# A change to a kernel

A Trainium2 kernel in raw Bass. Each change is traced through the code before it is run; then its result is given, and at the end why.

## The inputs

From the reference program:

~~~python
D_MODEL = 1024
BATCH = 1
SEQ = 256
DEPTH = 1
CONV_DIM = 512
CONV_WIDTH = 31
CONV_GROUPS = 8
N_HEADS = 8
HEAD_DIM = 64
ATTN_DIM = N_HEADS * HEAD_DIM
Q_BLOCK = 128
N_EXPERTS = 64
TOP_K = 8
N_GROUPS = 8
TOPK_GROUPS = 4
EXPERT_DIM = 256
SHARED_DIM = 256
ROUTED_SCALE = 2.5
TOKEN_CHUNK_MAX = 1024
EPS = 1e-6
OFF_CONV = 0
OFF_Q = OFF_CONV + 2 * CONV_DIM
OFF_K = OFF_Q + ATTN_DIM
OFF_V = OFF_K + ATTN_DIM
OFF_F = OFF_V + ATTN_DIM
OFF_GC = OFF_F + N_HEADS
OFF_GA = OFF_GC + D_MODEL
IN_COLS = OFF_GA + D_MODEL
kernel_name = "hybrid_conformer_fox_moe_block"
_drawn_inputs = setup_inputs
def setup_inputs(seed: int = 0) -> dict:
    key = jax.random.key(seed)
    ks = jax.random.split(key, 24)
    L, D = DEPTH, D_MODEL
    f32 = jnp.float32
    def nrm(k, shape, scale):
        return jax.random.normal(k, shape, f32) * scale
    return {
        "x": nrm(ks[0], (BATCH, SEQ, D), 1.0),
        "c": nrm(ks[1], (BATCH, D), 1.0),
        "w_ada": nrm(ks[2], (L, D, 6 * D), 0.1 * D ** -0.5),
        "b_ada": nrm(ks[3], (L, 6 * D), 0.02),
        "norm1_g": 1.0 + nrm(ks[4], (L, D), 0.02),
        "w_in": nrm(ks[5], (L, D, IN_COLS), D ** -0.5),
        "w_dw": nrm(ks[6], (L, CONV_WIDTH, CONV_DIM), CONV_WIDTH ** -0.5),
        "b_dw": nrm(ks[7], (L, CONV_DIM), 0.02),
        "conv_gn_g": 1.0 + nrm(ks[8], (L, CONV_DIM), 0.02),
        "conv_gn_b": nrm(ks[9], (L, CONV_DIM), 0.02),
        "w_conv_out": nrm(ks[10], (L, CONV_DIM, D), CONV_DIM ** -0.5),
        "q_norm_g": 1.0 + nrm(ks[11], (L, HEAD_DIM), 0.02),
        "k_norm_g": 1.0 + nrm(ks[12], (L, HEAD_DIM), 0.02),
        "b_forget": 2.0 + nrm(ks[13], (L, N_HEADS), 0.1),
        "w_attn_out": nrm(ks[14], (L, ATTN_DIM, D), ATTN_DIM ** -0.5),
        "w_out": nrm(ks[15], (L, D, D), D ** -0.5),
        "norm2_g": 1.0 + nrm(ks[16], (L, D), 0.02),
        "w_router": nrm(ks[17], (L, D, N_EXPERTS), D ** -0.5),
        "router_bias": nrm(ks[18], (L, N_EXPERTS), 0.01),
        "w_experts_gate_up": nrm(ks[19], (L, N_EXPERTS, D, 2 * EXPERT_DIM), D ** -0.5),
        "w_experts_down": nrm(ks[20], (L, N_EXPERTS, EXPERT_DIM, D), EXPERT_DIM ** -0.5),
        "w_shared_gate_up": nrm(ks[21], (L, D, 2 * SHARED_DIM), D ** -0.5),
        "w_shared_down": nrm(ks[22], (L, SHARED_DIM, D), SHARED_DIM ** -0.5),
    }
def setup_inputs(seed=0):
    import zlib
    import numpy as np
    out = dict(_drawn_inputs(seed))
    spreads = {}
    factors = {'b_ada': 3.036,
     'norm1_g': 8.0,
     'w_dw': 2.863,
     'b_dw': 8.0,
     'conv_gn_g': 8.0,
     'conv_gn_b': 8.0,
     'q_norm_g': 8.0,
     'k_norm_g': 8.0,
     'b_forget': 8.0,
     'w_attn_out': 3.801,
     'norm2_g': 8.0,
     'router_bias': 6.606}
    for name, (base, spread) in spreads.items():
        noise = np.random.default_rng([zlib.crc32(name.encode()), seed]).standard_normal(out[name].shape)
        drawn = base * np.exp(spread * noise) if base else spread * noise
        out[name] = __import__('jax').numpy.asarray(drawn.astype(out[name].dtype))
    for name, factor in factors.items():
        out[name] = (out[name] * factor).astype(out[name].dtype)
    return out
~~~

## The kernel

This version passes the check below. Parts that the changes do not touch are left out, as marked.

~~~python
import concourse.bass as bass
from concourse import mybir
from contextlib import ExitStack
def hybrid_conformer_fox_moe_block(
    nc, x, c, w_ada, b_ada, norm1_g, w_in, w_dw, b_dw, conv_gn_g, conv_gn_b, w_conv_out, q_norm_g,
    k_norm_g, b_forget, w_attn_out, w_out, norm2_g, w_router, router_bias, w_experts_gate_up,
    w_experts_down, w_shared_gate_up, w_shared_down, out,
):
    fp32, fp32r, i32, bf16 = mybir.dt.float32, mybir.dt.float32r, mybir.dt.int32, mybir.dt.bfloat16
    ALU = mybir.AluOpType
    ACT = mybir.ActivationFunctionType
    AX = mybir.AxisListType.X
    PART = 128
    SEQ, D = x.shape[1], x.shape[2]
    TH = SEQ // PART
    KD = D // PART
    TAPS, CONV = w_dw.shape[1], w_dw.shape[2]
    KC = CONV // PART
    HEADS, HD = b_forget.shape[1], q_norm_g.shape[1]
    E, F = w_experts_gate_up.shape[1], w_experts_down.shape[2]
    KF = F // PART
    ATT = HEADS * HD
    OFF_Q = 2 * CONV
    OFF_F = OFF_Q + 3 * ATT
    OFF_G = OFF_F + HEADS
    GROUPS, EPG, TOPG, TOPK = 8, 8, 4, 8
    ROUTED_SCALE = 2.5
    EPS = 1e-6
    W = 512
    SLOTS = SEQ * TOPK
    PADDED = SLOTS + PART
    NW = 4
    CAND = 2 * E
    T_START, T_EXP = 2, 2 + CAND
    GU, DN = KD * 2 * F, KF * D
    SLOTW = GU + DN
    NBUF = 5
    BUFW = KD * W
    NEG = -1.0e30
    LOWEST = -87.0
    WHOLE = 8388608.0
    ctx = ExitStack()
    with ctx:
        def sb(name, shape, dt=fp32):
            return ctx.enter_context(nc.sbuf_tensor(name, shape, dt))
        def sem(name):
            return ctx.enter_context(nc.semaphore(name))
        with nc.sbuf_tensor("ring", [PART, 4 * SLOTW], fp32) as ring:
            pass
        with nc.sbuf_tensor("first_weights", [PART, (NW - 1) * SLOTW], fp32) as first_weights:
            with nc.sbuf_tensor("split", [PART, SLOTW], fp32r) as split:
                pass
        raw = sb("raw", [PART, NW * SLOTW])
        with ExitStack() as early:
            def sbe(name, shape, dt=fp32):
                return early.enter_context(nc.sbuf_tensor(name, shape, dt))
# ... lines 57 to 74 left out
        hT = sb("hT", [PART, KD, PART])
        aT = sb("aT", [PART, KF, PART])
        early_rest = sb("early_rest", [PART, 9 * PART])
        work = sb("work", [PART, KD * PADDED])
        xs = sb("xs", [PART, TH, D])
        gate2 = sb("gate2", [PART, D])
        SI = sb("SI", [PART, TH, PART])
        ST = sb("ST", [PART, SEQ], fp32r)
        iota = sb("iota", [PART, PADDED])
# ... lines 84 to 90 left out
        def view(t, at, n, k=None):
            v = t[:, at:at + n]
            return v if k is None else v.rearrange("p (k n) -> p k n", k=k)
        TAIL = NBUF * BUFW
        IN_SPLIT = TAIL - (NW - 1) * SLOTW
# ... lines 96 to 119 left out
        AU = view(misc, 0, 1024, KC)
        BU = view(misc, 1024, 1024, KC)
# ... lines 122 to 130 left out
        probT = view(work, 13184, 768, 2)
        h2T = view(work, 10368, 2048, KD)
        sq2 = view(work, 0, 2 * D, TH)
        shT = hT[:, 0:4, :].rearrange("p (m k) n -> p m (k n)", m=2)
        shg = hT[:, 4:8, :].rearrange("p (m k) n -> p m (k n)", m=2)
        r = {n: work[:, 3072 + 128 * i:3200 + 128 * i].rearrange("p (t e) -> p t e", t=TH)
             for i, n in enumerate(("z", "s", "b", "e", "m", "rep", "sel"))}
# ... lines 138 to 162 left out
        SS = split[:, 0:IN_SPLIT].rearrange("p (b t s) -> p b t s", b=2, t=TH)
        hs = work[:, :].rearrange("p (k s) -> p k s", k=KD)
        act = sg
        bank = [ctx.enter_context(nc.psum_tensor(f"bank{i}", [PART, W], fp32)) for i in range(8)]
        acc = bank[4:8]
        psU, psY, psM = bank[0], bank[1:3], bank[3]
        def cols(w, n):
            return w[0, :, n:n + W].rearrange("(k p) n -> p k n", p=PART)
# ... lines 171 to 180 left out
        (AOUT, COUT, WOUT, SHGU, SHD) = (21, 22, 23, 25, 26)
        MOD = [order.index(("mod", j)) for j in range(4)]
        ADA2 = [order.index(("ada", j)) for j in range(8)]
        UNIT_PIECE = [order.index(("in", u // 2)) for u in range(18)]
        def used_by():
            done = {"mod": lambda j: (mod_rows, j + 1), "in": lambda j: (unit_done, 2 * j + 2),
                    "ada": lambda j: (adac_ready, j + 1)}
            users = [done[kind](j) for kind, j in order]
            return users + [(ya_done, 4), (yc_done, 4), (mo_done, 3), (mo_done, 4), (sgu_done, 2), (shared_done, 1)]
        def piece(n):
            k, m = pieces[n].shape[1:]
            return view(ring, (n % NBUF) * BUFW, k * m, k)
        def w_gu(b):
            return view(raw, b * SLOTW, GU, KD)
        def w_dn(b):
            return view(raw, b * SLOTW + GU, DN, KF)
# ... lines 197 to 203 left out
        cst, pool_chain, sel_ready, aug_zero, iota_ready, pad_ready = map(sem, (
            "cst", "pool_chain", "sel_ready", "aug_zero", "iota_ready", "pad_ready"))
# ... lines 206 to 226 left out
        h2_ready, h2T_ps, h2T_ready, logit_done, sgu_done, shg_ready, shT_ready = map(sem, (
            "h2_ready", "h2T_ps", "h2T_ready", "logit_done", "sgu_done", "shg_ready", "shT_ready"))
        cnt_done, left_ready, tcol_ready, tally_ps, tally_in, tally_ready = map(sem, (
            "cnt_done", "left_ready", "tcol_ready", "tally_ps", "tally_in", "tally_ready"))
# ... lines 231 to 233 left out
        E_ready, m1_done, SS_ready, gather_ps, gather_out_act, gather_out_dve, tabs_ready = map(sem, (
            "E_ready", "m1_done", "SS_ready", "gather_ps", "gather_out_act", "gather_out_dve", "tabs_ready"))
        big_gu, trio_gu, big_dn, trio_dn, h2r_hi, h2r_lo = map(sem, (
            "big_gu", "trio_gu", "big_dn", "trio_dn", "h2r_hi", "h2r_lo"))
        hT_ready, silu_done, act_ready, t_done, aT_ready, si_ready, sit_done, st_ready = map(sem, (
            "hT_ready", "silu_done", "act_ready", "t_done", "aT_ready", "si_ready", "sit_done", "st_ready"))
        y_hi, y_lo, shared_done, all_done, fin_gated, fin_dve, fin_pool = map(sem, (
            "y_hi", "y_lo", "shared_done", "all_done", "fin_gated", "fin_dve", "fin_pool"))
        BIG, MID, SMALL = 1, 2, (0, 3)
        TRIO_COLS = [(MID, 0), (MID, 32), (SMALL[0], 64), (SMALL[1], 96)]
        TRIO_WINDOWS = [(MID, 0, 64), (SMALL[0], 64, 32), (SMALL[1], 96, 32)]
        def trio_rank(s, g, n_big, n_trio):
            return n_big + g if s == MID else n_big + n_trio + 2 * g + SMALL.index(s)
        def loop_counts(engine):
            n_trio = engine.value_load(tab[0:1, 0:1], min_val=2, max_val=19)
            n_big = engine.value_load(tab[0:1, 1:2], min_val=3, max_val=E - 1)
            return n_trio, n_big
        def window_of(engine, j):
            return engine.value_load(tab[0:1, bass.ds(j + T_START, 1)], min_val=0, max_val=SLOTS)
        def expert_of(engine, j):
            return engine.value_load(tab[0:1, bass.ds(j + T_EXP, 1)], min_val=0, max_val=E - 1)
        MOD_B = [1, 2, 3, 4]
        H1T_B = [5, 6, 7, 0]
        UNIT_B = [1, 2, 3, 4]
        UNITS = ["g", "g", "a", "a", "q", "q", "k", "k", "v", "v"] + ["m"] * 8
        S_B, PT_B, O_B, M_B = [0, 1, 3, 5], 2, 4, [6, 7]
        MEAN_B = [6, 5]
# ... lines 261 to 263 left out
        def _(sp):
            sp.dma_start(crow, c[0].rearrange("(k p) -> k p", p=PART)).then_inc(c_in, 16)
            sp.dma_start(bada[0:PART:32, :, :], b_ada[0].rearrange("(q k n) -> q k n", q=4, k=3)).then_inc(bada_in, 16)
            sp.dma_start(xs[:, :, :], x[0].rearrange("(t p) d -> p t d", p=PART)).then_inc(x_in, 16)
            users = used_by()
            for n in range(len(pieces)):
                if n >= NBUF:
                    sp.wait_ge(*users[n - NBUF])
                    sp.wait_ge(piece_in[n % NBUF], 16 * (n // NBUF))
                sp.dma_start(piece(n), pieces[n]).then_inc(piece_in[n % NBUF], 16)
            def load_gu(b, e):
                sp.dma_start(w_gu(b), w_experts_gate_up[0, bass.ds(e, 1), :, :].rearrange(
                    "o (p k) n -> p (o k) n", p=PART)).then_inc(gu_in[b], 16)
            def load_dn(b, e):
                sp.dma_start(w_dn(b), w_experts_down[0, bass.ds(e, 1), :, :].rearrange(
                    "o (p k) n -> p (o k) n", p=PART)).then_inc(dn_in[b], 16)
            sp.wait_ge(*users[COUT])
            sp.wait_ge(*users[WOUT])
            sp.wait_ge(*users[WOUT + 1])
            sp.wait_ge(tabs_ready, 1)
            e = expert_of(sp, 0)
            load_gu(BIG, e)
            load_dn(BIG, e)
            sp.wait_ge(tally_ready, 1)
            n_trio, n_big = loop_counts(sp)
            for s in (MID,) + SMALL:
                e = expert_of(sp, trio_rank(s, 0, n_big, n_trio))
                if s == SMALL[0]:
                    sp.wait_ge(*users[SHGU])
                    sp.wait_ge(*users[SHD])
                if s == SMALL[1]:
                    sp.wait_ge(gather_ps, 4 * KD)
                load_gu(s, e)
                load_dn(s, e)
            def load_big(g):
                e = expert_of(sp, g)
                sp.wait_ge(big_gu, g)
                load_gu(BIG, e)
                sp.wait_ge(big_dn, g)
                load_dn(BIG, e)
            with sp.Fori(1, n_trio) as g:
                load_big(g)
                es = [expert_of(sp, trio_rank(s, g, n_big, n_trio)) for s in (MID,) + SMALL]
                sp.wait_ge(trio_gu, g)
                for s, e in zip((MID,) + SMALL, es):
                    load_gu(s, e)
                sp.wait_ge(trio_dn, g)
                for s, e in zip((MID,) + SMALL, es):
                    load_dn(s, e)
            with sp.Fori(n_trio, n_big) as g:
                load_big(g)
            for t in range(TH):
                for n in range(2):
                    sp.wait_ge((fin_pool, fin_dve)[t], n + 1)
                    sp.dma_start(out[0, t * PART:(t + 1) * PART, n * W:(n + 1) * W],
                                 xs[:, t, n * W:(n + 1) * W]).then_inc(out_done, 16)
            sp.wait_ge(out_done, 16 * TH * 2)
        @block.gpsimd
        def _(pool):
            chain = [0]
            def link(ins):
                chain[0] += 1
                ins.then_inc(pool_chain, 1)
                pool.wait_ge(pool_chain, chain[0])
# ... lines 328 to 378 left out
            pool.iota(iota[:, :], pattern=[[1, PADDED]], base=0, channel_multiplier=0,
                      allow_small_or_imprecise_dtypes=True).then_inc(iota_ready, 1)
            pool.wait_ge(iota_ready, 1)
            pool.wait_ge(left_ready, 1)
# ... lines 383 to 391 left out
            link(pool.tensor_scalar(na, na, many[:, 1:2], other, ALU.max, ALU.max))
            pool.tensor_scalar(tab[0:1, 1:2], nb, 1.0, na, ALU.add, ALU.max).then_inc(tally_ready, 1)
            pool.wait_ge(SS_ready, 8)
            pool.wait_ge(tabs_ready, 1)
            pool.memset(hs[:, :, SLOTS:PADDED], 0.0).then_inc(pad_ready, 1)
            for i in range(2):
                pool.wait_ge(fin_gated, i + 1)
                xo = xs[:, 0, i * W:(i + 1) * W]
                pool.tensor_tensor(xo, xo, iota[:, i * W:(i + 1) * W], ALU.add).then_inc(fin_pool, 1)
        @block.scalar
        def _(a):
            chain = [0]
            def link(ins):
                chain[0] += 1
                ins.then_inc(act_chain, 1)
                a.wait_ge(act_chain, chain[0])
# ... lines 408 to 413 left out
            for i, g in enumerate((q_norm_g, k_norm_g)):
                for half in range(2):
                    a.dma_start(qkrow[i:i + 1, half * HD:(half + 1) * HD], g).then_inc(row_in, 16)
            a.dma_start(bf[:, :], b_forget[0].rearrange("(h o) -> h o", o=1)).then_inc(bf_in, 16)
            with nc.allow_non_contiguous_dma(reason="eight columns of w_in"):
# ... lines 419 to 433 left out
            def ada_out(j):
                dst = (gate1, shift2, G2, gate2[:, :])[j // 2][:, (j % 2) * W:(j % 2) * W + W]
                a.wait_ge(ada_done, j + 1)
                a.activation(dst, bank[ADA2_B[j]][:, :], ACT.Identity if j // 2 == 2 else ACT.Copy,
                             bias=1.0 if j // 2 == 2 else 0.0).then_inc(ada2_out, 1)
            for u, kind in enumerate(UNITS[:10]):
# ... lines 440 to 456 left out
                if u == 7:
                    a.wait_ge(fpart_done, 1)
                    a.activation(fpart, bank[5][:, 0:SEQ], ACT.Copy).then_inc(fpart_out, 1)
                if u in (1, 4, 5, 6, 7, 8, 9):
                    ada_out({1: 0, 4: 2, 5: 3, 6: 4, 7: 5, 8: 6, 9: 7}[u])
# ... lines 462 to 471 left out
            def gate_out(h):
                a.wait_ge(unit_done, 10 + h + 1)
                a.activation(gates[:, 2 * h:2 * h + 2, :], bank[M_B[h % 2]][:, :].rearrange("p (k n) -> p k n", k=2),
                             ACT.Copy).then_inc(unit_out_act, 1)
            def head_exp(h):
                a.wait_ge(max_done, 2 * h + 2)
                if h >= 2:
                    a.wait_ge(pT_done, h - 1)
                ps, o = bank[S_B[h % 4]], 6 if h % 2 == 0 else 10
                a.activation(prob[:, h % 2, 0:PART], ps[:, 0:PART], ACT.Exp, bias=st2[:, o:o + 1],
                             accum_out=st2[:, o + 2:o + 3])
                a.activation(prob[:, h % 2, PART:3 * PART], ps[:, PART:3 * PART], ACT.Exp, bias=st2[:, o + 1:o + 2],
                             accum_out=st2[:, o + 3:o + 4]).then_inc(exp_done, 1)
# ... lines 485 to 507 left out
            def exp_z(t):
                a.wait_ge(z_ready, t + 1)
                a.activation(r["e"][:, t], r["z"][:, t], ACT.Exp, scale=-1.0).then_inc(ez_ready, 1)
            def h2_hi(t):
                a.wait_ge(h2_ready, 2 * t + 2)
                a.activation(h2r[0][:, t, :], h2[:, t, :], ACT.Copy).then_inc(h2r_hi, 1)
            for t in range(TH):
                a.wait_ge(x1_ready, 2 * t + 2)
# ... lines 516 to 523 left out
                for i in range(2):
                    a.wait_ge(h2T_ps, 2 * t + i + 1)
                    a.activation(h2T[:, 4 * i:4 * i + 4, t * PART:(t + 1) * PART],
                                 bank[4 + 2 * t + i][:, :].rearrange("p (k n) -> p k n", k=4), ACT.Copy).then_inc(h2T_ready, 1)
            h2_hi(1)
            exp_z(1)
            a.wait_ge(sgu_done, 1)
            a.activation(shg, bank[1][:, :].rearrange("p (k n) -> p k n", k=2), ACT.Silu).then_inc(shg_ready, 1)
            a.wait_ge(tally_ps, 1)
            a.activation(many, bank[6][0:1, 0:3], ACT.Copy).then_inc(tally_in, 1)
            a.wait_ge(tabs_ready, 1)
            a.wait_ge(tally_ready, 1)
            n_trio, n_big = loop_counts(a)
            for i in range(0, 4 * KD, 2):
                a.wait_ge(gather_ps, i + 1)
                a.activation(hs[:, i % KD, (i // KD) * W:(i // KD) * W + W], bank[0][:, :], ACT.Copy).then_inc(gather_out_act, 1)
            a.wait_ge(gather_out_dve, 2 * KD)
            a.wait_ge(gather_out_act, 2 * KD)
            a.wait_ge(pad_ready, 1)
            def big_input(g):
                p = window_of(a, g)
                a.activation(hT[:, :, :], hs[:, :, bass.ds(p, PART)], ACT.Copy).then_inc(hT_ready, 1)
            def trio_input(g):
                for s, c, n in TRIO_WINDOWS:
                    p = window_of(a, trio_rank(s, g, n_big, n_trio))
                    ins = a.activation(hT[:, :, c:c + n], hs[:, :, bass.ds(p, n)], ACT.Copy)
                ins.then_inc(hT_ready, 1)
            def gate():
                a.activation(sg[:, :].rearrange("s (k f) -> s f k", k=KF), psU[:, 0:F].rearrange("s (f k) -> s f k", k=KF),
                             ACT.Silu).then_inc(silu_done, 1)
            def turned(i):
                a.wait_ge(t_done, i + 1)
                a.activation(aT[:, :, :], psM[:, 0:F].rearrange("p (k n) -> p k n", k=KF), ACT.Copy).then_inc(aT_ready, 1)
            def outputs(i, down, count):
                a.wait_ge(down, count)
                a.wait_ge(st_ready, i + 2)
                for n in range(2):
                    a.activation(y2[:, 0, n * W:(n + 1) * W], psY[n][:, :], ACT.Copy, scale=wcol[:, 0:1]).then_inc(y_hi, 1)
            big_input(0)
            with a.Fori(0, n_trio) as g:
                a.wait_ge(big_gu, g + 1)
                gate()
# ... lines 566 to 580 left out
        def _(v):
            chain = [0]
            def link(ins):
                chain[0] += 1
                ins.then_inc(dve_chain, 1)
                v.wait_ge(dve_chain, chain[0])
            def rstd(t=0, n=TH):
                v.tensor_scalar(st2[:, 2 + t:2 + t + n], st2[:, t:t + n], 1.0 / D, EPS, ALU.mult, ALU.add).then_inc(sqrt_in, 1)
            def rstd2(done, t=0, n=TH):
                ms, root, r0, e, r1 = (st2[:, c + t:c + t + n] for c in (2, 4, 6, 8, 14))
                v.wait_ge(sqrt_out, done)
                link(v.reciprocal(r0, root))
                link(v.tensor_tensor(e, r0, r0, ALU.mult))
                link(v.tensor_tensor(e, e, ms, ALU.mult))
                link(v.tensor_scalar(e, e, -0.5, 1.5, ALU.mult, ALU.add))
                link(v.tensor_tensor(r1, r0, e, ALU.mult))
# ... lines 597 to 624 left out
            def mod_row_out(j):
                v.wait_ge(mod_rows, j + 1)
                v.tensor_copy(mod_row[:, j, :], bank[MOD_B[j]][:, :]).then_inc(mod_rows_out, 1)
            def mod_column(j):
                ks = slice(4 * (j // 2), 4 * (j // 2) + 4)
                b = bank[MOD_B[j]]
                v.wait_ge(mod_cols, j + 1)
                if j % 2 == 0:
                    link(v.tensor_tensor(modt[:, ks], b[:, 0:4], g1col[:, ks], ALU.mult))
                    v.tensor_tensor(G1[:, ks], modt[:, ks], b_scale[:, ks], ALU.add).then_inc(mod_ready, 1)
                else:
                    v.tensor_tensor(shift1[:, ks], b[:, 0:4], b_shift[:, ks], ALU.add).then_inc(mod_ready, 1)
            def h1_out(i):
                v.wait_ge(mod_ready, i + 1)
                v.wait_ge(h1T_ps, i + 1)
                for kk in range(2):
                    k = 2 * i + kk
                    v.tensor_scalar(h1T[:, k, :], bank[H1T_B[i]][:, kk * SEQ:(kk + 1) * SEQ], G1[:, k:k + 1],
                                    shift1[:, k:k + 1], ALU.mult, ALU.add).then_inc(h1T_dve, 1)
# ... lines 644 to 656 left out
            def gated(u):
                v.wait_ge(unit_done, u + 1)
                v.wait_ge(unit_out_act, u - 1)
                k = 2 * (u - 2)
                v.tensor_tensor(upad[:, k:k + 2, TAPS - 1:TAPS - 1 + SEQ],
                                bank[UNIT_B[u % 4]][:, :].rearrange("p (k n) -> p k n", k=2),
                                gsig[:, k:k + 2, :], ALU.mult).then_inc(unit_out_dve, 1)
# ... lines 664 to 672 left out
            def taps(n):
                first, last = taps_done[0], min(taps_done[0] + n, TAPS)
                taps_done[0] = last
                if first == last:
                    return
                with v.Fori(first, last) as j:
                    for k in range(KC):
                        v.wait_ge(conv_step, (j - 1) * KC + k + 1)
                        v.scalar_tensor_tensor(cacc[:, k, :], upad[:, k, bass.ds(j, SEQ)], convc[:, k, bass.ds(j, 1)],
                                               cacc[:, k, :], ALU.mult, ALU.add).then_inc(conv_step, 1)
# ... lines 683 to 711 left out
            def head_max(h):
                ps = bank[S_B[h % 4]]
                v.wait_ge(s_done, h + 1)
                o = 6 if h % 2 == 0 else 10
                v.tensor_reduce(st2[:, o:o + 1], ps[:, 0:PART], AX, ALU.max, negate=True).then_inc(max_done, 1)
                v.tensor_reduce(st2[:, o + 1:o + 2], ps[:, PART:3 * PART], AX, ALU.max, negate=True).then_inc(max_done, 1)
            def head_norm(h):
                o = 8 if h % 2 == 0 else 12
                v.wait_ge(exp_done, h + 1)
                link(v.reciprocal(st2[:, o:o + 2], st2[:, o:o + 2]))
                v.tensor_scalar(prob[:, h % 2, 0:PART], prob[:, h % 2, 0:PART], st2[:, o:o + 1], None, ALU.mult)
                v.tensor_scalar(prob[:, h % 2, PART:3 * PART], prob[:, h % 2, PART:3 * PART], st2[:, o + 1:o + 2],
                                None, ALU.mult).then_inc(p_ready, 1)
            def head_pT(h):
                v.wait_ge(pT_done, h + 1)
                if h >= 2:
                    v.wait_ge(o_done, h - 1)
                v.tensor_copy(probT[:, h % 2, :], bank[PT_B][:, 0:3 * PART]).then_inc(pT_out, 1)
            def head_out(h):
                if h % 2 == 1:
                    v.wait_ge(o_done, h + 1)
                    v.tensor_copy(oT[:, h // 2, :], bank[O_B][:, 0:SEQ]).then_inc(o_out, 1)
# ... lines 734 to 784 left out
            def h2_lo(t):
                v.wait_ge(h2r_hi, t + 1)
                v.wait_ge(h2T_ps, 2 * t + 2)
                v.tensor_tensor(h2r[1][:, t, :], h2[:, t, :], h2r[0][:, t, :].bitcast(fp32), ALU.subtract).then_inc(h2r_lo, 1)
            def clip(t):
                v.wait_ge(logit_done, t + 1)
                v.tensor_scalar(r["z"][:, t], bank[3 * t][:, 0:E], LOWEST, None, ALU.max).then_inc(z_ready, 1)
# ... lines 792 to 867 left out
            def emat(q):
                qs = slice(q * W, (q + 1) * W)
                link(v.tensor_scalar(Emat[:, qs], iota[0:E, qs], eend[:, 0:1], None, ALU.is_ge))
                v.scalar_tensor_tensor(Emat[:, qs], iota[0:E, qs], ecum[:, 0:1], Emat[:, qs].bitcast(fp32),
                                       ALU.is_ge, ALU.subtract).then_inc(E_ready, 1)
# ... lines 873 to 876 left out
            def select(q):
                for t in range(TH):
                    v.wait_ge(m1_done, 2 * q + t + 1)
                    if q >= 2:
                        v.wait_ge(gather_ps, KD * (q - 1))
                    v.tensor_tensor(SS[:, q % 2, t, :], bank[(6 if q == 0 else 2) + t][:, :], iota[:, q * W:(q + 1) * W],
                                    ALU.is_equal).then_inc(SS_ready, 1)
            select(0)
            v.wait_ge(shg_ready, 1)
            v.wait_ge(sgu_done, 2)
            v.tensor_tensor(shT, shg, bank[2][:, :].rearrange("p (k n) -> p k n", k=2), ALU.mult).then_inc(shT_ready, 1)
            for t in range(TH):
                v.tensor_scalar(wt[:, t, :], wt[:, t, :], st2[:, t:t + 1], ROUTED_SCALE, ALU.mult, ALU.mult)
            v.wait_ge(tally_ready, 1)
            for q in range(4):
                for i in range(KD * q + 1, KD * (q + 1), 2):
                    if i == KD * q + 3 and q < 3:
                        emat(q + 1)
                    if i == KD * q + 5 and q < 3:
                        select(q + 1)
                    v.wait_ge(gather_ps, i + 1)
                    v.tensor_copy(hs[:, i % KD, q * W:(q + 1) * W], bank[1][:, :]).then_inc(gather_out_dve, 1)
            n_trio, n_big = loop_counts(v)
            v.wait_ge(gather_ps, 4 * KD)
            v.tensor_scalar(ST[:, :], iota[:, 0:SEQ], 0.0, None, ALU.mult).then_inc(st_ready, 1)
            def select_tokens(p, e, c, n):
                for t in range(TH):
                    ins = v.tensor_scalar(SI[:, t, c:c + n], iota[:, bass.ds(p, n)], slotm[:, t, bass.ds(e, 1)],
                                          wt[:, t, bass.ds(e, 1)], ALU.is_equal, ALU.mult)
                return ins
            def big_si(g):
                select_tokens(window_of(v, g), expert_of(v, g), 0, PART).then_inc(si_ready, 1)
            def trio_si(g):
                for s, c, n in TRIO_WINDOWS:
                    j = trio_rank(s, g, n_big, n_trio)
                    ins = select_tokens(window_of(v, j), expert_of(v, j), c, n)
                ins.then_inc(si_ready, 1)
            def product(i):
                v.wait_ge(silu_done, i + 1)
                v.tensor_tensor(act[:, :].rearrange("s (k f) -> s k f", k=KF), sg[:, :].rearrange("s (k f) -> s k f", k=KF),
                                psU[:, F:2 * F].rearrange("s (f k) -> s k f", k=KF), ALU.mult).then_inc(act_ready, 1)
                v.wait_ge(sit_done, i + 1)
                v.tensor_scalar(ST[:, :], psU[:, 0:SEQ], 0.0, None, ALU.is_gt)
                v.reduce_sum(wcol[:, 0:1], psU[:, 0:SEQ], AX).then_inc(st_ready, 1)
            def outputs(i):
                for n in range(2):
                    v.wait_ge(y_hi, i * 2 + n + 1)
                    v.scalar_tensor_tensor(y2[:, 1, n * W:(n + 1) * W], psY[n][:, :], wcol[:, 0:1],
                                           y2[:, 0, n * W:(n + 1) * W].bitcast(fp32), ALU.mult, ALU.subtract).then_inc(y_lo, 1)
            v.tensor_scalar(y2[:, :, :], iota[:, 0:2 * D].rearrange("p (s d) -> p s d", s=2), 0.0, None,
                            ALU.mult).then_inc(y_lo, 2)
            big_si(0)
            with v.Fori(0, n_trio) as g:
# ... lines 930 to 937 left out
                big_si(g + 1)
                outputs(g + n_trio)
            for i in range(2 * TH):
                t, n = divmod(i, 2)
                v.wait_ge(all_done, i + 1)
                v.tensor_tensor(iota[:, i * W:(i + 1) * W], acc[i][:, :], gate2[:, n * W:(n + 1) * W], ALU.mult).then_inc(fin_gated, 1)
                if i >= 2:
                    v.wait_ge(fin_gated, i + 1)
                    xo = xs[:, t, n * W:(n + 1) * W]
                    v.tensor_tensor(xo, xo, iota[:, i * W:(i + 1) * W], ALU.add).then_inc(fin_dve, 1)
        @block.tensor
        def _(pe):
            mm, tr = nc.tensor.matmul, nc.tensor.transpose
            def arrived(n):
                pe.wait_ge(piece_in[n % NBUF], 16 * (n // NBUF + 1))
                return piece(n)
# ... lines 954 to 956 left out
            def ada(j):
                b = bank[ADA2_B[j - 4]]
                pe.wait_ge(adac_pool, j - 3)
                mm(b[:, :], ones[:, :], adac[:, j % 2, :], start=True, stop=True).then_inc(ada_done, 1)
            pe.wait_ge(row_in, 16 * 8)
            pe.wait_ge(vec_in, 32)
# ... lines 963 to 967 left out
            def mod_piece(j):
                w, b = arrived(MOD[j]), bank[MOD_B[j]]
                for k in range(KD):
                    ins = mm(b[32 * (k % 4):32 * (k % 4) + 32, :], sc_pad[:, k, :], w[:, k, :], start=(k < 4), stop=(k >= 4))
                ins.then_inc(mod_rows, 1)
            def mod_columns(j):
                pe.wait_ge(mod_rows_out, j + 1)
                for m in range(4):
                    ins = mm(bank[MOD_B[j]][:, m:m + 1], mod_row[:, j, m * PART:(m + 1) * PART], ones[:, 0:1], start=True, stop=True)
                ins.then_inc(mod_cols, 1)
# ... lines 978 to 996 left out
            def project_in(u, halves):
                w = piece(UNIT_PIECE[u])
                b = bank[UNIT_B[u % 4] if u < 10 else M_B[u % 2]]
                for kk in halves:
                    m = 2 * (u % 2) + kk
                    for k in range(KD):
                        ins = mm(b[:, kk * SEQ:(kk + 1) * SEQ], w[:, k, m * PART:(m + 1) * PART],
                                 h1T[:, k, :], start=(k == 0), stop=(k == KD - 1))
                if kk == 1:
                    ins.then_inc(unit_done, 1)
            def forget_and_stats():
                pe.wait_ge(sel_ready, 1)
                pe.wait_ge(fpart_out, 1)
                mm(bank[5][0:HEADS, 0:SEQ], fsel[:, :], fpart, start=True, stop=True).then_inc(f_done, 1)
                pe.wait_ge(unit_out_act, 6)
                for k in range(2 * KC):
                    q = 32 * (k % 4)
                    ins = mm(bank[6][q:q + 32, 0:SEQ], headsum[:, k, :], qksq[:, k, :], start=(k < 4), stop=(k >= 4))
                ins.then_inc(qkstat, 1)
# ... lines 1016 to 1070 left out
            def transposes(h):
                pe.wait_ge(p_ready, h + 1)
                if h >= 1:
                    pe.wait_ge(pT_out, h)
                for i in range(3):
                    o = i * PART
                    ins = tr(bank[PT_B][:, o:o + PART], prob[:, h % 2, o:o + PART], ident[:, :])
                ins.then_inc(pT_done, 1)
            def values(p):
                b = bank[O_B]
                pe.wait_ge(pT_out, 2 * p + 2)
                if p >= 1:
                    pe.wait_ge(o_out, p)
                for c, pc, t, first in ((0, 0, 0, True), (PART, PART, 0, True), (PART, SEQ, 1, False)):
                    for h in (2 * p, 2 * p + 1):
                        base = 64 * (h % 2)
                        ins = mm(b[base:base + HD, c:c + PART], v_sb[:, t, h * HD:(h + 1) * HD], probT[:, h % 2, pc:pc + PART],
                                 start=first, stop=(c == 0 or not first))
                ins.then_inc(o_done, 2)
# ... lines 1090 to 1096 left out
            def gate_half(i):
                u = 10 + i // 2
                if i % 2 == 0:
                    arrived(UNIT_PIECE[u])
                    if u >= 12:
                        pe.wait_ge(unit_out_act, 8 + u - 11)
                project_in(u, (i % 2,))
# ... lines 1104 to 1125 left out
            def project(w, src, i, done):
                for kk in range(2):
                    m = 2 * i + kk
                    for k in range(KC):
                        ins = mm(bank[3 + i][:, kk * SEQ:(kk + 1) * SEQ], w[:, k, m * PART:(m + 1) * PART],
                                 src[:, k, :], start=(k == 0), stop=(k == KC - 1))
                ins.then_inc(done, 1)
# ... lines 1133 to 1161 left out
            def h2_turned(t):
                for i in range(2):
                    pe.wait_ge(h2_ready, 2 * t + i + 1)
                    for kk in range(4):
                        k = 4 * i + kk
                        ins = tr(bank[4 + 2 * t + i][:, kk * PART:(kk + 1) * PART], h2[:, t, k * PART:(k + 1) * PART], ident[:, :])
                    ins.then_inc(h2T_ps, 1)
            def router_logits(t):
                for k in range(KD):
                    if k % 4 == 0:
                        pe.wait_ge(h2T_ready, 2 * t + k // 4 + 1)
                    ins = mm(bank[3 * t][:, 0:E], h2T[:, k, t * PART:(t + 1) * PART], router[:, k, :], start=(k == 0), stop=(k == KD - 1))
                ins.then_inc(logit_done, 1)
            def shared_up(t, m, ks=range(KD)):
                for k in ks:
                    ins = mm(bank[1 + m // 2][:, (m % 2) * SEQ + t * PART:(m % 2) * SEQ + (t + 1) * PART],
                             wsh[:, k, m * PART:(m + 1) * PART], h2T[:, k, t * PART:(t + 1) * PART], start=(k == 0), stop=(k == KD - 1))
                return ins
# ... lines 1180 to 1213 left out
            pe.wait_ge(tcol_ready, 3)
            mm(bank[6][0:1, 0:3], ones[:, 0:1], tcol, start=True, stop=True).then_inc(tally_ps, 1)
            shared_up(0, 3, range(0, 4))
            pe.wait_ge(tabs_ps_in, 1)
            mm(bank[7][0:1, 0:CAND], startv, perm, start=True, stop=True)
            mm(bank[7][0:1, CAND:2 * CAND], expc[:, :], perm, start=True, stop=True).then_inc(tabs_ps, 1)
            shared_up(0, 3, range(4, KD))
            pe.wait_ge(slotT_out, 1)
            for t in range(TH):
                ins = tr(bank[3][0:E, t * PART:(t + 1) * PART], slotm[:, t, :], ident[:, :])
            ins.then_inc(slotT_ps, 1)
            shared_up(1, 2)
            def shared_down():
                w = arrived(SHD)
                pe.wait_ge(shT_ready, 1)
                for t in range(TH):
                    for n in range(2):
                        for k in range(KF):
                            ins = mm(acc[2 * t + n][:, :], shT[:, k, t * PART:(t + 1) * PART], w[:, k, n * W:(n + 1) * W],
                                     start=(k == 0), stop=False)
                ins.then_inc(shared_done, 1)
            def select(q):
                pe.wait_ge(E_ready, q + 1)
                for t in range(TH):
                    if q >= 1:
                        pe.wait_ge(SS_ready, 2 * (q - 1) + t + 1)
                    mm(bank[(6 if q == 0 else 2) + t][:, :], slotT[:, t * PART:(t + 1) * PART], Emat[:, q * W:(q + 1) * W],
                       start=True, stop=True).then_inc(m1_done, 1)
            pe.wait_ge(tally_in, 1)
            pe.wait_ge(tabs_ready, 1)
            select(0)
            shared_up(1, 3).then_inc(sgu_done, 1)
            for q in range(4):
                pe.wait_ge(SS_ready, 2 * q + 2)
                if q == 0:
                    pe.wait_ge(h2r_lo, 2)
                if q == 1:
                    shared_down()
                for k in range(KD):
                    i = q * KD + k
                    if k == KD // 2 and q < 3:
# ... lines 1255 to 1257 left out
                    if i >= 2:
                        pe.wait_ge((gather_out_act, gather_out_dve)[i % 2], i // 2)
                    for s in range(2):
                        for t in range(TH):
                            ins = mm(bank[i % 2][:, :], h2r[s][:, t, k * PART:(k + 1) * PART], SS[:, q % 2, t, :],
                                     start=(s == t == 0), stop=(s == 1 and t == TH - 1))
                    ins.then_inc(gather_ps, 1)
            pe.wait_ge(gather_out_act, 2 * KD)
            pe.wait_ge(gather_out_dve, 2 * KD)
            PASSES = [(t, n, s) for t in range(TH) for n in range(2) for s in range(2)]
            def scatter(passes, stop=False):
                for t, n, s in passes:
                    ins = mm(acc[2 * t + n][:, :], ST[:, t * PART:(t + 1) * PART], y2[:, s, n * W:(n + 1) * W],
                             start=False, stop=(stop and s == 1))
                return ins
            def both(i):
                pe.wait_ge(y_lo, i * 2 + 2)
                scatter(PASSES[:5])
                pe.wait_ge(act_ready, i + 1)
                for k in range(KF):
                    ins = tr(psM[:, k * PART:(k + 1) * PART], act[:, k * PART:(k + 1) * PART], ident[:, :])
                ins.then_inc(t_done, 1)
                scatter(PASSES[5:])
                pe.wait_ge(si_ready, i + 1)
                for t in range(TH):
                    ins = tr(psU[:, t * PART:(t + 1) * PART], SI[:, t, :], ident[:, :])
                ins.then_inc(sit_done, 1)
                pe.wait_ge(aT_ready, i + 1)
            def big(i, g):
                wg, wd = w_gu(BIG), w_dn(BIG)
                pe.wait_ge(hT_ready, i + 1)
                pe.wait_ge(st_ready, i + 1)
                pe.wait_ge(gu_in[BIG], g * 16 + 16)
                for k in range(KD):
                    ins = mm(psU[:, :], hT[:, k, :], wg[:, k, :], start=(k == 0), stop=(k == KD - 1))
                ins.then_inc(big_gu, 1)
                both(i)
                pe.wait_ge(dn_in[BIG], g * 16 + 16)
                for n in range(2):
                    for k in range(KF):
                        ins = mm(psY[n][:, :], aT[:, k, :], wd[:, k, n * W:(n + 1) * W], start=(k == 0), stop=(k == KF - 1))
                ins.then_inc(big_dn, 1)
            def trio(i, g):
                pe.wait_ge(hT_ready, i + 1)
                pe.wait_ge(st_ready, i + 1)
                for s in (MID,) + SMALL:
                    pe.wait_ge(gu_in[s], g * 16 + 16)
                for k in range(KD):
                    for s, c in TRIO_COLS:
                        ins = mm(psU[c:c + 32, :], hT[:, k, c:c + 32], w_gu(s)[:, k, :], start=(k == 0), stop=(k == KD - 1))
                ins.then_inc(trio_gu, 1)
                both(i)
                for s in (MID,) + SMALL:
                    pe.wait_ge(dn_in[s], g * 16 + 16)
                for n in range(2):
                    for k in range(KF):
                        for s, c in TRIO_COLS:
                            ins = mm(psY[n][c:c + 32, :], aT[:, k, c:c + 32], w_dn(s)[:, k, n * W:(n + 1) * W],
                                     start=(k == 0), stop=(k == KF - 1))
                ins.then_inc(trio_dn, 1)
            pe.wait_ge(tally_ready, 1)
            n_trio, n_big = loop_counts(pe)
            with pe.Fori(0, n_trio) as g:
                big(g * 2, g)
                trio(g * 2 + 1, g)
            with pe.Fori(n_trio, n_big) as g:
                big(g + n_trio, g)
            pe.wait_ge(st_ready, n_big + n_trio + 1)
            pe.wait_ge(y_lo, n_big * 2 + n_trio * 2 + 2)
            for i in range(2 * TH):
                scatter(PASSES[2 * i:2 * i + 2], stop=True).then_inc(all_done, 1)
_INS = ["x", "c", "w_ada", "b_ada", "norm1_g", "w_in", "w_dw", "b_dw", "conv_gn_g", "conv_gn_b", "w_conv_out",
        "q_norm_g", "k_norm_g", "b_forget", "w_attn_out", "w_out", "norm2_g", "w_router", "router_bias",
        "w_experts_gate_up", "w_experts_down", "w_shared_gate_up", "w_shared_down"]
def kernel(**inputs):
# ... lines 1333 to 1338 left out
    for name in _INS:
        a = _np.ascontiguousarray(inputs[name])
        arrays[f"in_{name}_dram"] = a
        args.append(nc.dram_tensor(f"in_{name}_dram", a.shape, _mybir.dt.from_np(a.dtype), kind="ExternalInput").ap())
    out = nc.dram_tensor("out_dram", inputs["x"].shape, _mybir.dt.float32, kind="ExternalOutput").ap()
# ... lines 1344 to 1346 left out
~~~

## The check

Each version is built for the chip and then run in the instruction-level simulator with its race detector on. The run must end, and the outputs must be finite and agree with the reference within bounds. A version can fail by a data race, a semaphore race, a deadlock, NaN or inf, wrong values, a read of memory that it has not written, or a refusal by the build. The simulator fills memory that was never written with NaN and refuses most reads of bytes that still belong to an earlier tile. The race detector takes semaphore waits and drains, with what follows from them, as order. Queue order serves between TensorE's matmuls and transposes, except in the row-tile case below; on another engine it does not order a compute instruction's write after an earlier compute instruction's read, whatever the distance. It also counts as data races, when nothing orders them, two engines on one PSUM bank and 32-partition quadrant, reads included; two matmuls from different row tiles of one tiling mode into one bank and quadrant; and two Pool instructions in which different Q7 cores both read or both write the same 16 partitions, the cores being counted from each operand's start partition. A wait on an engine's compute instruction covers its earlier compute instructions. Most reads of SBUF or PSUM bytes last written under another tensor's name are refused, padding included.

## Change 1, to the kernel above

~~~diff
--- before.py
+++ after.py
@@ -131,7 +131,7 @@
         probT = view(work, 13184, 768, 2)
         h2T = view(work, 10368, 2048, KD)
         sq2 = view(work, 0, 2 * D, TH)
-        shT = hT[:, 0:4, :].rearrange("p (m k) n -> p m (k n)", m=2)
+        shT = view(early_rest, 0, KF * SEQ, KF)
         shg = hT[:, 4:8, :].rearrange("p (m k) n -> p m (k n)", m=2)
         r = {n: work[:, 3072 + 128 * i:3200 + 128 * i].rearrange("p (t e) -> p t e", t=TH)
              for i, n in enumerate(("z", "s", "b", "e", "m", "rep", "sel"))}
@@ -235,6 +235,7 @@
             "E_ready", "m1_done", "SS_ready", "gather_ps", "gather_out_act", "gather_out_dve", "tabs_ready"))
         big_gu, trio_gu, big_dn, trio_dn, h2r_hi, h2r_lo = map(sem, (
             "big_gu", "trio_gu", "big_dn", "trio_dn", "h2r_hi", "h2r_lo"))
+        hT_half = sem("hT_half")
         hT_ready, silu_done, act_ready, t_done, aT_ready, si_ready, sit_done, st_ready = map(sem, (
             "hT_ready", "silu_done", "act_ready", "t_done", "aT_ready", "si_ready", "sit_done", "st_ready"))
         y_hi, y_lo, shared_done, all_done, fin_gated, fin_dve, fin_pool = map(sem, (
@@ -286,20 +287,21 @@
             load_dn(BIG, e)
             sp.wait_ge(tally_ready, 1)
             n_trio, n_big = loop_counts(sp)
-            for s in (MID,) + SMALL:
-                e = expert_of(sp, trio_rank(s, 0, n_big, n_trio))
-                if s == SMALL[0]:
-                    sp.wait_ge(*users[SHGU])
-                    sp.wait_ge(*users[SHD])
-                if s == SMALL[1]:
-                    sp.wait_ge(gather_ps, 4 * KD)
-                load_gu(s, e)
-                load_dn(s, e)
+            es = [expert_of(sp, trio_rank(s, 0, n_big, n_trio)) for s in (MID,) + SMALL]
+            load_gu(MID, es[0])
+            load_dn(MID, es[0])
+            sp.wait_ge(*users[SHGU])
+            load_gu(SMALL[0], es[1])
+            sp.wait_ge(gather_ps, 4 * KD)
+            load_gu(SMALL[1], es[2])
+            sp.wait_ge(*users[SHD])
+            load_dn(SMALL[0], es[1])
+            load_dn(SMALL[1], es[2])
             def load_big(g):
                 e = expert_of(sp, g)
                 sp.wait_ge(big_gu, g)
                 load_gu(BIG, e)
-                sp.wait_ge(big_dn, g)
+                sp.wait_ge(big_dn, g * 2)
                 load_dn(BIG, e)
             with sp.Fori(1, n_trio) as g:
                 load_big(g)
@@ -307,13 +309,13 @@
                 sp.wait_ge(trio_gu, g)
                 for s, e in zip((MID,) + SMALL, es):
                     load_gu(s, e)
-                sp.wait_ge(trio_dn, g)
+                sp.wait_ge(trio_dn, g * 2)
                 for s, e in zip((MID,) + SMALL, es):
                     load_dn(s, e)
             with sp.Fori(n_trio, n_big) as g:
                 load_big(g)
-            for t in range(TH):
-                for n in range(2):
+            for n in range(2):
+                for t in range(TH):
                     sp.wait_ge((fin_pool, fin_dve)[t], n + 1)
                     sp.dma_start(out[0, t * PART:(t + 1) * PART, n * W:(n + 1) * W],
                                  xs[:, t, n * W:(n + 1) * W]).then_inc(out_done, 16)
@@ -395,9 +397,9 @@
             pool.wait_ge(tabs_ready, 1)
             pool.memset(hs[:, :, SLOTS:PADDED], 0.0).then_inc(pad_ready, 1)
             for i in range(2):
-                pool.wait_ge(fin_gated, i + 1)
+                pool.wait_ge(fin_gated, 2 * i + 1)
                 xo = xs[:, 0, i * W:(i + 1) * W]
-                pool.tensor_tensor(xo, xo, iota[:, i * W:(i + 1) * W], ALU.add).then_inc(fin_pool, 1)
+                pool.tensor_tensor(xo, xo, iota[:, 2 * i * W:(2 * i + 1) * W], ALU.add).then_inc(fin_pool, 1)
         @block.scalar
         def _(a):
             chain = [0]
@@ -534,15 +536,25 @@
             a.wait_ge(tabs_ready, 1)
             a.wait_ge(tally_ready, 1)
             n_trio, n_big = loop_counts(a)
+            def big_half(p, half, done):
+                ks = slice(half * (KD // 2), (half + 1) * (KD // 2))
+                a.activation(hT[:, ks, :], hs[:, ks, bass.ds(p, PART)], ACT.Copy).then_inc(done, 1)
+            def big_input(g):
+                p = window_of(a, g)
+                big_half(p, 0, hT_half)
+                big_half(p, 1, hT_ready)
+            p0 = window_of(a, 0)
             for i in range(0, 4 * KD, 2):
+                if i == 4 * KD - 2:
+                    a.wait_ge(pad_ready, 1)
+                    a.wait_ge(gather_out_dve, 2 * KD - 2)
+                    a.wait_ge(gather_out_act, 2 * KD - 1)
+                    big_half(p0, 0, hT_half)
                 a.wait_ge(gather_ps, i + 1)
                 a.activation(hs[:, i % KD, (i // KD) * W:(i // KD) * W + W], bank[0][:, :], ACT.Copy).then_inc(gather_out_act, 1)
             a.wait_ge(gather_out_dve, 2 * KD)
             a.wait_ge(gather_out_act, 2 * KD)
-            a.wait_ge(pad_ready, 1)
-            def big_input(g):
-                p = window_of(a, g)
-                a.activation(hT[:, :, :], hs[:, :, bass.ds(p, PART)], ACT.Copy).then_inc(hT_ready, 1)
+            big_half(p0, 1, hT_ready)
             def trio_input(g):
                 for s, c, n in TRIO_WINDOWS:
                     p = window_of(a, trio_rank(s, g, n_big, n_trio))
@@ -555,11 +567,10 @@
                 a.wait_ge(t_done, i + 1)
                 a.activation(aT[:, :, :], psM[:, 0:F].rearrange("p (k n) -> p k n", k=KF), ACT.Copy).then_inc(aT_ready, 1)
             def outputs(i, down, count):
-                a.wait_ge(down, count)
                 a.wait_ge(st_ready, i + 2)
                 for n in range(2):
+                    a.wait_ge(down, count * 2 + n - 1)
                     a.activation(y2[:, 0, n * W:(n + 1) * W], psY[n][:, :], ACT.Copy, scale=wcol[:, 0:1]).then_inc(y_hi, 1)
-            big_input(0)
             with a.Fori(0, n_trio) as g:
                 a.wait_ge(big_gu, g + 1)
                 gate()
@@ -938,10 +949,10 @@
                 big_si(g + 1)
                 outputs(g + n_trio)
             for i in range(2 * TH):
-                t, n = divmod(i, 2)
+                n, t = divmod(i, 2)
                 v.wait_ge(all_done, i + 1)
-                v.tensor_tensor(iota[:, i * W:(i + 1) * W], acc[i][:, :], gate2[:, n * W:(n + 1) * W], ALU.mult).then_inc(fin_gated, 1)
-                if i >= 2:
+                v.tensor_tensor(iota[:, i * W:(i + 1) * W], acc[2 * t + n][:, :], gate2[:, n * W:(n + 1) * W], ALU.mult).then_inc(fin_gated, 1)
+                if t == 1:
                     v.wait_ge(fin_gated, i + 1)
                     xo = xs[:, t, n * W:(n + 1) * W]
                     v.tensor_tensor(xo, xo, iota[:, i * W:(i + 1) * W], ALU.add).then_inc(fin_dve, 1)
@@ -1223,15 +1234,14 @@
                 ins = tr(bank[3][0:E, t * PART:(t + 1) * PART], slotm[:, t, :], ident[:, :])
             ins.then_inc(slotT_ps, 1)
             shared_up(1, 2)
-            def shared_down():
+            def shared_down(outs):
                 w = arrived(SHD)
                 pe.wait_ge(shT_ready, 1)
-                for t in range(TH):
-                    for n in range(2):
-                        for k in range(KF):
-                            ins = mm(acc[2 * t + n][:, :], shT[:, k, t * PART:(t + 1) * PART], w[:, k, n * W:(n + 1) * W],
-                                     start=(k == 0), stop=False)
-                ins.then_inc(shared_done, 1)
+                for t, n in outs:
+                    for k in range(KF):
+                        ins = mm(acc[2 * t + n][:, :], shT[:, k, t * PART:(t + 1) * PART], w[:, k, n * W:(n + 1) * W],
+                                 start=(k == 0), stop=False)
+                return ins
             def select(q):
                 pe.wait_ge(E_ready, q + 1)
                 for t in range(TH):
@@ -1248,7 +1258,9 @@
                 if q == 0:
                     pe.wait_ge(h2r_lo, 2)
                 if q == 1:
-                    shared_down()
+                    shared_down(((0, 0), (0, 1), (1, 0)))
+                    pe.wait_ge(tally_ready, 1)
+                    n_trio, n_big = loop_counts(pe)
                 for k in range(KD):
                     i = q * KD + k
                     if k == KD // 2 and q < 3:
@@ -1262,8 +1274,8 @@
                             ins = mm(bank[i % 2][:, :], h2r[s][:, t, k * PART:(k + 1) * PART], SS[:, q % 2, t, :],
                                      start=(s == t == 0), stop=(s == 1 and t == TH - 1))
                     ins.then_inc(gather_ps, 1)
+            shared_down(((1, 1),)).then_inc(shared_done, 1)
             pe.wait_ge(gather_out_act, 2 * KD)
-            pe.wait_ge(gather_out_dve, 2 * KD)
             PASSES = [(t, n, s) for t in range(TH) for n in range(2) for s in range(2)]
             def scatter(passes, stop=False):
                 for t, n, s in passes:
@@ -1285,10 +1297,12 @@
                 pe.wait_ge(aT_ready, i + 1)
             def big(i, g):
                 wg, wd = w_gu(BIG), w_dn(BIG)
-                pe.wait_ge(hT_ready, i + 1)
+                pe.wait_ge(hT_half, g + 1)
                 pe.wait_ge(st_ready, i + 1)
                 pe.wait_ge(gu_in[BIG], g * 16 + 16)
                 for k in range(KD):
+                    if k == KD // 2:
+                        pe.wait_ge(hT_ready, i + 1)
                     ins = mm(psU[:, :], hT[:, k, :], wg[:, k, :], start=(k == 0), stop=(k == KD - 1))
                 ins.then_inc(big_gu, 1)
                 both(i)
@@ -1296,7 +1310,7 @@
                 for n in range(2):
                     for k in range(KF):
                         ins = mm(psY[n][:, :], aT[:, k, :], wd[:, k, n * W:(n + 1) * W], start=(k == 0), stop=(k == KF - 1))
-                ins.then_inc(big_dn, 1)
+                    ins.then_inc(big_dn, 1)
             def trio(i, g):
                 pe.wait_ge(hT_ready, i + 1)
                 pe.wait_ge(st_ready, i + 1)
@@ -1314,18 +1328,17 @@
                         for s, c in TRIO_COLS:
                             ins = mm(psY[n][c:c + 32, :], aT[:, k, c:c + 32], w_dn(s)[:, k, n * W:(n + 1) * W],
                                      start=(k == 0), stop=(k == KF - 1))
-                ins.then_inc(trio_dn, 1)
-            pe.wait_ge(tally_ready, 1)
-            n_trio, n_big = loop_counts(pe)
+                    ins.then_inc(trio_dn, 1)
             with pe.Fori(0, n_trio) as g:
                 big(g * 2, g)
                 trio(g * 2 + 1, g)
             with pe.Fori(n_trio, n_big) as g:
                 big(g + n_trio, g)
             pe.wait_ge(st_ready, n_big + n_trio + 1)
-            pe.wait_ge(y_lo, n_big * 2 + n_trio * 2 + 2)
-            for i in range(2 * TH):
-                scatter(PASSES[2 * i:2 * i + 2], stop=True).then_inc(all_done, 1)
+            for n in range(2):
+                pe.wait_ge(y_lo, n_big * 2 + n_trio * 2 + n + 1)
+                for t in range(TH):
+                    scatter([(t, n, 0), (t, n, 1)], stop=True).then_inc(all_done, 1)
 _INS = ["x", "c", "w_ada", "b_ada", "norm1_g", "w_in", "w_dw", "b_dw", "conv_gn_g", "conv_gn_b", "w_conv_out",
         "q_norm_g", "k_norm_g", "b_forget", "w_attn_out", "w_out", "norm2_g", "w_router", "router_bias",
         "w_experts_gate_up", "w_experts_down", "w_shared_gate_up", "w_shared_down"]
~~~

### Trace

1. Diff in order.
 - `shT` moves from `hT[:, 0:4, :]` to `early_rest` columns 0..511.
 - New semaphore `hT_half`.
 - SP splits the first loads of slots 0 and 3, takes `big_dn`/`trio_dn` at `g * 2`, and stores by n, then t.
 - Pool's final adds use `fin_gated` at 1 and 3, and `iota` blocks 0 and 2.
 - ACT gets `big_half`, with the first half of `hT` filled before gather 30. `outputs` waits per half.
 - DVE's end loop is transposed.
 - PE's `shared_down` is split as 3+1 outputs and `loop_counts(pe)` moves to q == 1. The `gather_out_dve` wait goes, `big` waits per half, `*_dn` counts twice per group, and the final scatters run n-major.

2. `shT` shape. `view(early_rest, 0, KF * SEQ, KF)` is 512 of 1152 columns, as [128, 2, 256]. `shg` and the `bank[2]` view are also [128, 2, 256]. DVE's `tensor_tensor(shT, shg, ...)` writes all 512 columns under the name `early_rest`, and `shared_down` reads them after `shT_ready`. It has one PSUM input and one SBUF input, legal on VectorE. Does something else live in `early_rest`? No printed line uses it. The sites that could are in lines left out, so nothing is rested on them.

3. Why it moves: `big_half(p0, 0, ...)` now writes `hT[:, 0:4]` before `shared_down(((1, 1),))`. With `shT` gone, no printed reader of columns 0:4 remains at that time. `shg` is still `hT[:, 4:8]`; ACT overwrites it only after `gather_out_dve` 16. DVE's product comes before its gather copies, so that wait covers the read of `shg`.

4. Slots in columns. GU = 4096, DN = 2048, SLOTW = 6144, BUFW = 4096. SHGU = 25 lies at ring 0..4095. SHD = 26 lies at 4096..6143 (2 × 1024). Slot 0's gu is 0..4095 and its dn is 4096..6143, an exact match. `load_gu(SMALL[0])` follows `sgu_done` 2, attached to the last `shared_up(1, 3)`, and the PE completes matmuls in order. `load_dn(SMALL[0])` follows `shared_done`, now on the last (1, 1) matmul. The SHD bytes therefore stay under `ring` until their last read.
 Slot 3 starts at 18432, where `split` starts. Its gu load still follows `gather_ps` 32, which covers all PE reads of `SS` and `h2r`, and its dn load follows that in SP order.

5. Could SP's new order form a cycle? SP waits for `sgu_done`, `gather_ps` 32, then `shared_done`. PE reaches all three without any slot load: the first `gu_in` wait is inside `big`. Slots 1 and 2 are loaded already. No cycle.

6. ACT's early half, i from 0 to 30 by 2. At i = 30 the ACT copies done are 0, 2, ..., 28, so `gather_out_act` reaches 15, equal to `2 * KD - 1`. DVE's 14th copy is i = 27, equal to `2 * KD - 2`. The first half of `hs` is k = 0..3, whose last writers are i = 24..27. ACT's 26 and DVE's 27 are both covered. Copies 29, 30 and 31 write k = 5, 6 and 7, disjoint from k = 0..3 for any window p ≤ 2048.
 The padding needs `pad_ready`. Pool waits for `SS_ready` 8, given by DVE's `select(3)` at i = 21, which needs no ACT copy 30. PE's gather 30 waits for `gather_out_act` 15, already given; gather 31 needs the DVE's 15th, i = 29, which needs only PE's gather 29. No deadlock.
 `p0` is loaded after `tabs_ready`, so its table entry is written.

7. Second half: after `gather_out_dve` 16 and `gather_out_act` 16, `big_half(p0, 1, hT_ready)` makes `hT_ready` 1. PE's `big(0, 0)` waits for `hT_half` 1, and at k = 4 for `hT_ready` 1. First loop, g = 5: `big(10, 5)` needs `hT_half` 6 (the initial one plus five `big_input` calls) and `hT_ready` 11. The next trio needs 12. In the second loop `big(g + n_trio, g)` still needs `hT_half` g + 1, one per big input. The calls in lines 566 to 580 keep the name `big_input`, whose total `hT_ready` increment stays one. ACT is the only producer of both.

8. Removed `gather_out_dve` wait on PE. Bank 1 is `psY[0]`, last read by DVE's copy of gather 31. PE writes it only after `both(0)`, which waits for `y_lo` 2. DVE issues that increment after all its copies, and a wait covers earlier instructions; `st_ready` 1 does too. Bank 0 keeps its `gather_out_act` 16 wait. Bank 3 (`psM`) was last read by DVE before `SS_ready` 8. All closed.

9. `shared_down` split: at q == 1, `SS_ready` 4 is met, so DVE has read banks 6 and 7 of `select(0)`. Banks 4, 5 and 6 are opened then, and bank 7 after q = 3. `select(1..3)` uses banks 2 and 3 only. The k = 0 matmul has `start=True`, which clears and sets bank 7's bits before any scatter with `start=False`. The Trainium skill's PSUM page makes this accumulation safe: each bank holds one group, and no later `start=True` falls in banks 4 to 7.

10. `loop_counts(pe)` at q == 1. `tally_ready` needs Pool, which needs `tally_in` and `left_ready`. PE issued `tally_ps` earlier and already waited for `tally_in`. DVE itself waits for `tally_ready` before its gather copies. Pool waits for nothing from q = 1 before it. Both names stay bound for the later loops.

11. Doubled down counts. Group g ends at 2g + 2. ACT waits `count * 2 + n - 1` with count g + 1: 2g + 1 for n = 0, 2g + 2 for n = 1. That the callers pass g + 1 is in left-out lines, but the parameter's old meaning with one increment per group fixes it. SP's reload at g waits for 2g, all of group g - 1. For g = 1 that is 2, correct.
 ACT reads bank 1 while PE writes bank 2: different banks. ACT's write to `y2[:, 0, 0:W]` follows the psY[0] matmul, which follows all scatters of `both(i)` in PE order. DVE reads bank 1 only after `y_hi`, when ACT has finished with it.
 `aT` is replaced after ACT's n = 1 wait, so both output halves have read it.

12. Tail. With N = n_big + n_trio, `y_lo` ends at 2N + 2, and its last n = 0 increment is 2N + 1. PE waits for 2N + 1, then 2N + 2. With 2N + 1 both `y2[:, 0, 0:W]` (through `y_hi`) and `y2[:, 1, 0:W]` are ready. PE order is (t, n) = (0,0), (1,0), (0,1), (1,1). DVE's `n, t = divmod(i, 2)` gives the same, reading banks 4, 6, 5, 7, while PE works on a later, different bank.
 Is the `iota` overwrite at i = 0 ordered after the last `big_si` read? `all_done` 1 follows `y_lo` 2N + 1, from an instruction after `big_si(g + 1)`, so it is.
 Pool i = 1 waits for `fin_gated` 3 and reads block 2, which is (t = 0, n = 1). DVE handles blocks 1 and 3 for t = 1. SP waits for `fin_pool` or `fin_dve` n + 1, matching each half stored.

13. Weighing: every changed count balances, and no printed line shows a conflict. The riskiest new access is ACT's early read of `hs[:, 0:4, ...]`, closed by `gather_out_dve` 14 with `gather_out_act` 15 and `pad_ready`. The residual doubt is an unseen user of `early_rest`. The forecast is a pass.

Verdict before the run: it passes the check (chance of passing: 86 in 100).

### Result

The version passed the check. It also gave the right result on a Trainium2 chip.

## Why change 1 passed

A near version failed with a data race:

~~~text
RaceCondition: Single-core race (core 0)
READ(hT) without proper synchronization with prior op WRITE(hT) which is Activation instruction #111, but this READ is only synchronized with Activation instructions through #110.
Prior Instruction I-791 : ACT Activation out=[dt.float32@hT_set:[[1024, 128], [1, 512]]] in=[dt.float32@work_set:R[Activation_tmp_789][[17408, 128], [2176, 4], [1, 128]], 0, 1, 0] func=ActivationFunctionType.Copy  update:S[hT_half]++1
[cut]
~~~

From that version to this one:

~~~diff
--- before.py
+++ after.py
@@ -132,5 +132,5 @@
         h2T = view(work, 10368, 2048, KD)
         sq2 = view(work, 0, 2 * D, TH)
-        shT = hT[:, 0:4, :].rearrange("p (m k) n -> p m (k n)", m=2)
+        shT = view(early_rest, 0, KF * SEQ, KF)
         shg = hT[:, 4:8, :].rearrange("p (m k) n -> p m (k n)", m=2)
         r = {n: work[:, 3072 + 128 * i:3200 + 128 * i].rearrange("p (t e) -> p t e", t=TH)
@@ -1276,4 +1276,5 @@
                     ins.then_inc(gather_ps, 1)
             shared_down(((1, 1),)).then_inc(shared_done, 1)
+            pe.wait_ge(gather_out_act, 2 * KD)
             PASSES = [(t, n, s) for t in range(TH) for n in range(2) for s in range(2)]
             def scatter(passes, stop=False):
~~~

The easiest place to break is ACT's early `big_half(p0, 0, hT_half)`. It writes `hT[:, 0:4]` before copy 30, while PE's `shared_down(((1, 1),))` still has to read `shT`. PE's last ACT wait before that read is `gather_out_act` 15 at gather 30. That covers ACT only through the copy just before `big_half`.

The line that keeps it right is `shT = view(early_rest, 0, KF * SEQ, KF)`, so the late matmuls no longer touch `hT`.

In the near version `shT` was `hT[:, 0:4, :]`. The message names a READ(hT) against Activation #111, whose output is printed as `[1, 512]`, 512 columns of `hT` (four blocks of 128), and which updates `hT_half`. The read is synchronized only through #110. The message does not print the reader; it is likely the (1, 1) matmul, since `big` waits for `hT_half` itself. The rule, that a read of what another engine wrote needs a wait covering the write, comes from the check and the message. On silicon that read could also meet the overwritten bytes (not run).

The other differing line, `pe.wait_ge(gather_out_act, 2 * KD)`, comes after that read and cannot order it. It holds `big`'s first write of `bank[0]` behind ACT's copy 30, which `hT_half` does not cover. No run shows that fault alone.

The trace in hindsight. The forecast was right. Step 3 decided it: it states that `big_half` writes `hT[:, 0:4]` before `shared_down(((1, 1),))` and that `shT` has left those columns. Step 6 closes the `hs` read with 14 DVE and 15 ACT copies, and step 8 names the kept wait for bank 0. Step 2 left open an unseen user of `early_rest`; the pass settles that for this program in the simulator. Steps 7 and 11 relied on left-out callers of `big_input` and `outputs`, and step 10 on left-out Pool lines; the pass bears these out.

To carry over. When an engine's write into a buffer is moved earlier and another engine's read of a view of that buffer is moved later, check that the two views share no bytes, or that a wait orders them. For a matmul gated by a new earlier semaphore, check also that its PSUM bank's last reader is covered.
